# A change to a kernel

A Trainium2 kernel in raw Bass. Each change is traced through the code before it is run; then its result is given, and at the end why.

## The inputs

From the reference program:

~~~python
D_MODEL = 1024
BATCH = 1
SEQ = 256
DEPTH = 2
CHUNK = 64
N_BRANCH = 3
POOL_GROUPS = 4
POOL_GW = 128
POOL_W = POOL_GROUPS * POOL_GW
POOL_WINDOWS = (2, 4, 8, 16)
ML_HEADS = 4
ML_DH = 128
ML_W = ML_HEADS * ML_DH
CONV_W = 4
FOX_HEADS = 8
FOX_DH = 64
FOX_W = FOX_HEADS * FOX_DH
Q_BLOCK = 128
D_FF = 2816
N_EXPERTS = 8
TOP_K = 2
D_FF_EXPERT = 3584
MOE_BLOCK = 128
NORM_EPS = 1e-6
IN_SIZES = (POOL_W, ML_W, ML_W, ML_W, ML_W, ML_HEADS, ML_HEADS, FOX_W, FOX_W, FOX_W, FOX_HEADS, N_BRANCH * D_MODEL)
IN_W = sum(IN_SIZES)
N_DENSE = (DEPTH + 1) // 2
N_MOE = DEPTH // 2
DEPTH_2 = 1
HEAD_DIM = 64
RWKV_HEADS = 6
RWKV_W = RWKV_HEADS * HEAD_DIM
D_DECAY_LORA = 64
D_AAA_LORA = 64
D_GATE_LORA = 128
RWKV_SPLITS = (RWKV_W, RWKV_W, RWKV_W, D_DECAY_LORA, D_AAA_LORA, D_GATE_LORA)
RWKV_COLS = sum(RWKV_SPLITS)
GN_EPS = 64e-5
NSA_Q_HEADS = 6
NSA_KV_GROUPS = 2
NSA_Q_PER_KV = NSA_Q_HEADS // NSA_KV_GROUPS
NSA_W = NSA_Q_HEADS * HEAD_DIM
NSA_N_BRANCH = 3
CMP_LEN = 32
def setup_inputs(seed=0):
    out = dict(first_inputs(seed))
    for name, value in second_inputs(seed + 1).items():
        if name != "x":
            out[name + "_2"] = value
    return out
def setup_inputs(seed=0):
    import zlib
    import numpy as np
    out = dict(_drawn_inputs(seed))
    spreads = {}
    factors = {'ml_b_i': 64.0,
     'post_mix_norm_2': 3.577,
     'pre_ffn_norm_2': 3.566,
     'post_ffn_norm_2': 18.462,
     'rw_k_k_2': 27.071,
     'rw_k_a_2': 4.239,
     'rw_gn_w_2': 4.492,
     'rw_gn_b_2': 5.612,
     'cmp_pe_k_2': 64.0,
     'cmp_pe_v_2': 8.0,
     's5_lam_re_2': 64.0,
     's5_lam_im_2': 26.096,
     's5_log_dt_2': 27.136,
     's5_b_re_2': 37.088,
     's5_b_im_2': 36.808,
     's5_c_re_2': 35.6,
     's5_c_im_2': 36.2,
     'conv_b_2': 3.63,
     'ple_norm_2': 35.787}
    for name, (base, spread) in spreads.items():
        noise = np.random.default_rng([zlib.crc32(name.encode()), seed]).standard_normal(out[name].shape)
        drawn = base * np.exp(spread * noise) if base else spread * noise
        out[name] = __import__('jax').numpy.asarray(drawn.astype(out[name].dtype))
    for name, factor in factors.items():
        out[name] = (out[name] * factor).astype(out[name].dtype)
    return out
~~~

## The kernel

This version passes the check below. Parts that the changes do not touch are left out, as marked.

~~~python
from contextlib import ExitStack
import numpy as np
import concourse.bass as bass
from concourse import mybir
F32 = mybir.dt.float32
I32 = mybir.dt.int32
ALU = mybir.AluOpType
ACT = mybir.ActivationFunctionType
AX = mybir.AxisListType
P = 128
T = 256
TT = T // P
D = 1024
KD = D // P
SLOTS = 7
# ... lines 16 to 21 left out
FOX_HEADS, FOX_DH = 8, 64
# ... lines 23 to 26 left out
RW_HEADS, HD, RW_W = 6, 64, 384
C2_WL, C2_GL, C2_Q, C2_KC, C2_KW, C2_G, C2_S5 = 1152, 1280, 1408, 1792, 2304, 2560, 2578
N_IN2 = 2834
CHUNK = 64
GN_EPS = 64e-5
NSA_HEADS = 6
# ... lines 33 to 36 left out
class Signal:
    def __init__(self, sem):
        self.sem, self.n = sem, 0
    def on(self, ins, by=1):
        ins.then_inc(self.sem, by)
        self.n += by
        return ins
# ... lines 44 to 46 left out
    def step(self, ins, signal=None):
        s = signal or self.own
        s.on(ins)
        self.e.wait_ge(s.sem, s.n)
    def wait(self, signal, n):
        self.e.wait_ge(signal.sem, n)
class Machine:
    def __init__(self, nc, a, ctx):
        self.nc, self.a, self.ctx = nc, a, ctx
        self.names = {}
        self.slots = SLOTS - 1
        sem = lambda name: ctx.enter_context(nc.semaphore(name))
# ... lines 59 to 64 stand in the diff
        self.dirty = [0, 0]
        self.plan, self.slot_of, self.load_no, self.last_use = [], [], [], []
# ... lines 67 to 74 left out
        self.bank = [ctx.enter_context(nc.psum_tensor(f"bank{i}", [P, 512], F32)) for i in range(8)]
# ... lines 76 to 80 left out
    def signals(self, n):
        got = self.pools[self.turn][self.taken:self.taken + n]
        self.taken += n
        assert len(got) == n, "more semaphores than a pool has"
        return [Signal(s) for s in got]
    def sem(self):
        return self.signals(1)[0].sem
# ... lines 88 to 131 left out
        ins = pe.matmul(out, lhsT, rhs, start=start, stop=stop, **kw)
# ... lines 133 to 229 left out
    m.xT = m.sb("xT", [P, KD, T])
# ... lines 231 to 239 left out
    m.eps = m.sb("eps", [P, 2])
# ... lines 241 to 246 left out
    m.at = {}
# ... lines 248 to 252 left out
        for t, table in enumerate(PARAM_ROWS):
# ... lines 254 to 341 left out
    for name, at, k in PARAM_ROWS[t]:
# ... lines 343 to 367 left out
def par(m, name, at=0, j=0, n=1):
    t, r = m.at[(name, at)]
    return m.param[:, t, r + j:r + j + n]
# ... lines 371 to 375 left out
        sq_ready, sum_ready, root_ready, wide_ready, spread, vchain = m.signals(6)
# ... lines 377 to 462 left out
        xg = m.ring[:, SLOTS - 1, 1024:1024 + KD * T].rearrange("p (k n) -> p k n", k=KD)
        rstd, wide = m.sb("norm_rstd", [P, T // 4], ctx=ctx), m.sb("norm_wide", [P, T], ctx=ctx)
        r = m.sb("norm_r", [P, T], ctx=ctx)
        sq_ready, xg_ready, sum_ready, root_ready, wide_ready, spread, r_ready, pair_ready, pair_out, vchain = m.signals(10)
# ... lines 467 to 564 left out
        bank = m.bank[6 + i % 2]
# ... lines 566 to 593 left out
        bank = self.m.bank[6 + i % 2]
# ... lines 595 to 660 left out
        one = m.sb(f"gate_one_{l}", [8, T], ctx=ctx)
# ... lines 662 to 910 left out
def attention(m, name, ctx, heads, put, fill=None, early=None):
    nc = m.nc
    n = len(heads)
    S = m.sb(f"S_{name}", [P, 2, 384], ctx=ctx)
    X = m.sb(f"X_{name}", [P, 2, 384], ctx=ctx)
# ... lines 916 to 918 left out
    sc_ready, vchain, s_ready, max_ready, x_ready, p_ready, pt_ready, pt_out, o_ready, o_out = m.signals(10)
# ... lines 920 to 1056 left out
    br_ready, sig_ready, br_out, ml_out, vchain, tile_done, pair_ready = m.signals(7)
# ... lines 1058 to 1173 left out
def gated_ffn(m, name, norm, l, keys, act_tile, act_tile_v, tail, extra_bufs, post=None, extra=None):
    nc = m.nc
    nf = D_FF // P
    pair_ready, sig_ready, act_ready, down_done, y_ready, vchain, achain = m.signals(7)
    sq_ready, xg_ready, x_ready, sum_ready, root_ready, wide_ready, spread, r_ready, scaled, h_ready = m.signals(10)
    with ExitStack() as ctx:
        xg = m.sb(f"{name}_xg", [P, KD, T], ctx=ctx)
# ... lines 1181 to 1187 left out
        with nc.Block() as block:
            @block.tensor
            def _(pe):
                slab = lambda which, f: m.slab(pe, (keys[which], f // 4 * 512))
                def down(f):
                    pe.wait_ge(act_ready.sem, f + 1)
                    w = slab(2, f)
                    for c in range(KD):
                        m.mm(pe, m.bank[4 + c // 2][:, (c % 2) * T:(c % 2 + 1) * T], w[:, f % 4, c * P:(c + 1) * P],
                             act[:, f % 4, :], f == 0 and c % 2 == 0, f == nf - 1, down_done if c == KD - 1 else None,
                             skip_group_check=True)
# ... lines 1199 to 1203 left out
                for f in range(nf):
# ... lines 1205 to 1208 left out
                    for h in range(2):
                        w = slab(h, f)
                        for k in range(KD):
                            if f == 0 and h == 0:
                                pe.wait_ge(xg_ready.sem, k + 1)
# ... lines 1214 to 1218 left out
                        if f == 0 and h == 0:
                            pe.wait_ge(sq_ready.sem, KD)
# ... lines 1221 to 1229 left out
            def _(act_e):
                k = Engine(act_e, achain.sem)
                root = lambda n: act_e.activation(rstd[:], m.bank[7][:, 0:T // 4], ACT.Sqrt, scale=1.0 / D,
                                                  bias=m.eps[:, 0:1]).then_inc(root_ready.sem, 1)
                if post:
                    root(0)
# ... lines 1236 to 1241 stand in the diff
                act_e.wait_ge(spread.sem, 2 if post else 1)
                act_e.activation(r[:], m.bank[6][:, 0:T], ACT.Copy).then_inc(r_ready.sem, 1)
                for f in range(nf):
                    act_tile(act_e, k, f, raw[:, f, :] if f < RAW_BLOCKS else m.bank[f % 4], gate[:, f % 2, :], bufs, sg)
            @block.vector
            def _(v):
                k = Engine(v, vchain.sem)
                def root(n):
# ... lines 1250 to 1252 left out
                if post:
                    root(1)
                    v.wait_ge(spread.sem, 1)
                for c in range(KD):
                    if post:
# ... lines 1258 to 1264 stand in the diff
                for f in range(nf):
                    if f >= 4:
# ... lines 1267 to 1274 left out
                    if f == 0:
                        for c in range(KD):
                            v.tensor_tensor(m.hT[:, c, :], xg[:, c, :], r[:], ALU.mult).then_inc(h_ready.sem, 1)
# ... lines 1278 to 1358 left out
        self.picked = spare[:, 2 * D:2 * D + GRP * T].rearrange("p (g n) -> p g n", g=GRP)
# ... lines 1360 to 1369 left out
        self.both = sb("both", [P, TT, 2, 8])
# ... lines 1371 to 1389 left out
class Prepared:
# ... lines 1391 to 1408 left out
        self.masks_done, self.step_size, self.turn_in, self.sines, self.gchain, self.vchain = self.m.signals(6)
# ... lines 1410 to 1423 left out
        k.step(g.affine_select(out=self.up, in_=self.up, compare_op=ALU.is_gt, fill=0.0, base=0,
                               pattern=[[1, P]], channel_multiplier=-1))
        k.step(g.affine_select(out=self.upi, in_=self.upi, compare_op=ALU.is_ge, fill=0.0, base=0,
                               pattern=[[1, P]], channel_multiplier=-1))
        k.step(g.affine_select(out=self.low, in_=self.low, compare_op=ALU.is_gt, fill=0.0, base=0,
                               pattern=[[-1, P]], channel_multiplier=1))
# ... lines 1430 to 1450 left out
    def scalar(self, act, part):
# ... lines 1452 to 1459 left out
        else:
            act.wait_ge(self.turn_in.sem, 1)
            act.activation(MAG, T1, ACT.Exp).then_inc(self.sines.sem, 1)
            act.activation(ABI, T0, ACT.Sin).then_inc(self.sines.sem, 1)
            act.activation(ABR, T3, ACT.Sin).then_inc(self.sines.sem, 1)
    def vector(self, v, part):
        m, NT, Bn, Bf, Cn, fib = self.m, self.NT, self.Bn, self.Bf, self.Cn, self.fib
        DT, MAG, TH, ABR, ABI, FR, FI, T0, T1, T2, T3, LR, LI = (self.pr[:, i, :] for i in range(13))
        k = Engine(v, self.vchain.sem)
# ... lines 1469 to 1519 left out
class Routes:
# ... lines 1521 to 1527 left out
    def start(self):
        self.vchain, self.gchain, self.consts, self.mask_ready, self.pos_ready, self.e_ready, self.top_ready, self.h_out, \
            self.first_sel, self.diag_ready, self.rb_ready, self.rb_out = self.m.signals(12)
def experts(m, x, prep, router, rt):
    nc = m.nc
    G, U, DN = m.bank[0:3], m.bank[3:6], m.bank[6:8]
    SC = [m.bank[i] for i in range(4)]
    chunk = lambda ap, cg, nb: ap.rearrange("p (b c r) -> p c b r", c=4, r=32)[:, cg]
# ... lines 1536 to 1543 stand in the diff
    a = m.a
    def count(eng):
        eng.wait_ge(steps_ready.sem, 1)
        return eng.value_load(x.steps[0:1, 3 * N_STEPS:3 * N_STEPS + 1], min_val=1, max_val=N_STEPS)
    half = GRP * 2
    with nc.Block() as block:
        @block.tensor
        def _(pe):
            def locate(e):
                pe.wait_ge(token_ready.sem, 1)
# ... lines 1554 to 1565 left out
            def expand(key, e, w, banks, ready, q0=0, q1=KD // 2):
                nb = waves(e)[w][1]
                for q in range(q0, q1):
                    s = m.slab(pe, (key, e, w, q))
                    for kk in range(2):
                        k = 2 * q + kk
                        for g in range(GRP):
                            for cg in range(4):
                                end = k == KD - 1 and g == GRP - 1 and cg == 3
                                m.mm(pe, banks[g][32 * cg:32 * cg + 32, 0:32 * nb], x.he[:, e % 2, g, k, :],
                                     chunk(s[:, kk, :], cg, nb), k == 0, k == KD - 1, ready if end else None,
                                     skip_group_check=True)
                    m.done_with_slab()
            def contract(e, w):
                nb = waves(e)[w][1]
                for b in range(nb):
                    s = m.slab(pe, ("ed", e, w, b // 4))
                    for g in range(GRP):
                        for cg in range(4):
                            first, last = w == 0 and b == 0, w == 1 and b == nb - 1
                            end = last and g == GRP - 1 and cg == 3
                            m.mm(pe, DN[g // 2][32 * cg:32 * cg + 32, (g % 2) * T:(g % 2 + 1) * T], x.actT[w][:, g, b, :],
                                 s[:, b % 4, cg * T:(cg + 1) * T], first and g % 2 == 0, last, d_done if end else None,
                                 skip_group_check=True)
                    if b % 4 == 3 or b == nb - 1:
                        m.done_with_slab()
            def bring():
                pe.wait_ge(weighed.sem, 2)
# ... lines 1594 to 1983 left out
class Second:
# ... lines 1985 to 2006 left out
        self.at, n = {}, 0
# ... lines 2008 to 2021 left out
    def project(self):
        m, at, slot = self.m, self.at, self.slot
# ... lines 2024 to 2026 left out
        xg1, xg, sq1, sq2 = slot(5, 0, KD, T), self.gates[:, 0:KD, :], mixT, rw[:, 0:KD, :]
# ... lines 2028 to 2038 left out
        with ExitStack() as ctx:
# ... lines 2040 to 2052 left out
            with m.nc.Block() as block:
# ... lines 2054 to 2254 left out
                def _(v):
# ... lines 2256 to 2315 left out
                    v.wait_ge(s_ready.sem, 1)
# ... lines 2317 to 2342 left out
                    v.wait_ge(o_ready.sem, 1)
# ... lines 2344 to 2346 left out
                def _(g_):
                    c = Engine(g_, gchain.sem)
# ... lines 2349 to 2370 left out
                    for x in range(2):
                        name = ("cmp_pe_k_2", "cmp_pe_v_2")[x]
                        for gr in range(2):
                            for e in range(2):
                                rows_ = slice(64 * e, 64 * e + 64)
# ... lines 2376 to 2393 left out
    def attend(self):
        m, slot = self.m, self.slot
        rw, av, t3, q, kv, vtok, gb, mixT = self.rw, self.av, self.t3, self.q, self.kv, self.vtok, self.gb, self.mixT
        self.rho, self.kappa, vch = rw[:, 0:3, :], rw[:, 3:6, :], rw[:, 6:9, :]
        self.beta, self.alpha = av, t3
        bonus = mixT[:, 0:3, :]
        LT, X, XT, PP = (slot(2, 768 * i, 12, CHUNK) for i in range(4))
        self.XT, self.LT, self.X, self.PP = XT, LT, X, PP
        self.KT, self.QB, self.QK = slot(2, 3072, 12, CHUNK), slot(4, 0, 12, CHUNK), slot(4, 768, 12, CHUNK)
        LM = [slot(3, 2048 + 768 * i, 12, CHUNK) for i in range(2)]
        Sc, Xs, PT = (slot(4, 1536 + 768 * i, 2, 384) for i in range(3))
        self.bt, self.kt = slot(5, 2304, TT, RW_W), slot(5, 3072, TT, RW_W)
        self.table = slot(6, 0, 2, self.NT, T)
        self.wglu = m.hT[:, 4:8, :].rearrange("p (k a) n -> p k (a n)", k=2)
        n_heads = 2 * NSA_HEADS
        LEVELS = 5
        sb = lambda name, *shape: m.sb(f"sec_{name}", [P, *shape], ctx=self.ctx)[:]
        self.vt = sb("v_tok", TT, RW_W)
        with ExitStack() as ctx:
            sb = lambda name, *shape: m.sb(f"sec_{name}", [P, *shape], ctx=ctx)[:]
            ob, rounds = sb("branches", NSA_HEADS, T), slot(3, 3584, 2, T)
# ... lines 2415 to 2421 stand in the diff
            out_of = lambda b, rows_, w: m.bank[b][rows_, 0:384].rearrange("p (b w) -> p b w", w=w)
            R2 = (slice(0, 64), slice(64, 128))
            turns = [(src, dst, t) for src, dst in ((self.beta, self.bt), (self.kappa, self.kt)) for t in range(TT)]
            with m.nc.Block() as block:
                @block.tensor
                def _(pe):
                    def products(keys, queries, bank0):
                        for p in range(3):
                            for t in range(TT):
                                for c in range(2):
                                    tok = slice(t * P + c * CHUNK, t * P + (c + 1) * CHUNK)
# ... lines 2433 to 2437 left out
                    def scores(i):
                        h, br = i % NSA_HEADS, i // NSA_HEADS
                        hp = R2[h % 2]
                        key = 2 + br + (0 if h // 3 == h % 2 else 4)
                        if i >= 2:
                            pe.wait_ge(s_ready.sem, i - 1)
# ... lines 2444 to 2447 left out
                    def turn(i):
                        pe.wait_ge(sm_ready.sem, i + 1)
                        if i:
                            pe.wait_ge(pt_out.sem, i)
# ... lines 2452 to 2454 left out
                    def values(i):
# ... lines 2456 to 2458 left out
                        pe.wait_ge(pt_out.sem, i + 1)
                        if i >= 2:
                            pe.wait_ge(o_out.sem, i // 2)
                        pe.matmul(o[:, 0:T], v[:, 0, :], PT[:, i % 2, 0:T], start=True, stop=True)
                        o_ready.on(pe.matmul(o[:, P:T], v[:, 1, :], PT[:, i % 2, T:384], start=False, stop=True,
                                             skip_group_check=True))
# ... lines 2465 to 2469 left out
                    def late_round(n):
# ... lines 2471 to 2479 left out
                        elif n <= 5:
                            if n == 5:
                                pe.wait_ge(late_out.sem, 5)
                            else:
                                pe.wait_ge(late_in.sem, 1)
# ... lines 2485 to 2514 left out
                    for n in range(1, LEVELS + 2):
# ... lines 2516 to 2522 left out
                        else:
                            pe.wait_ge(xt_out.sem, 2 * LEVELS)
# ... lines 2525 to 2554 left out
                def _(v):
# ... lines 2556 to 2569 left out
                    def divide(i):
                        b = i % 2
                        v.wait_ge(e_ready.sem, 2 * (i + 1))
# ... lines 2573 to 2575 left out
                    def late_shift(u):
                        x, mu = (vch[:, u - 1, :], 5 + u) if u else (rw[:, 2, :], 2)
                        v.wait_ge(late_out.sem, u + 1)
# ... lines 2579 to 2593 left out
                    for n in range(1, LEVELS + 2):
# ... lines 2595 to 2614 left out
                        v.wait_ge(o_ready.sem, 2 * n)
# ... lines 2616 to 2621 left out
                    v.wait_ge(late_out.sem, 6)
                    v.tensor_tensor(self.sw, vch, bonus, ALU.mult)
                @block.scalar
                def _(act):
                    def powers(i):
                        b = i % 2
                        act.wait_ge(max_ready.sem, i + 1)
                        if i >= 2:
                            act.wait_ge(pt_ready.sem, i - 1)
                        e_ready.on(act.activation(Xs[:, b, 0:P], Sc[:, b, 0:P], ACT.Exp, bias=mx[:, b, 0:1], accum_out=sm[:, b, 0:1]))
                        e_ready.on(act.activation(Xs[:, b, P:384], Sc[:, b, P:384], ACT.Exp, bias=mx[:, b, 1:2], accum_out=sm[:, b, 1:2]))
                    def turn_out(i):
                        act.wait_ge(pt_ready.sem, i + 1)
                        if i >= 2:
                            act.wait_ge(o_ready.sem, i - 1)
                        pt_out.on(act.activation(PT[:, i % 2, :], m.bank[2][:, 0:384], ACT.Copy))
                    def late_copy(u, bank):
                        act.wait_ge(late_ready.sem, u + 1)
                        if u >= 2:
                            act.wait_ge(late_in.sem, u - 1)
                        late_out.on(act.activation(late[:, u % 2, 1:], m.bank[bank][:, 0:T], ACT.Copy))
                    for i, (src, dst, t) in enumerate(turns):
                        act.wait_ge(turned.sem, i + 1)
                        turned_out.on(act.activation(dst[:, t, :], m.bank[4 + i % 4][:, 0:RW_W], ACT.Copy,
                                                     scale=-1.0 if src is self.beta else 1.0))
# ... lines 2647 to 2650 left out
                    for n in range(1, LEVELS + 2):
# ... lines 2652 to 2663 left out
                        if n == 4:
                            act.wait_ge(late_ready.sem, 5)
                            act.activation(self.us[:, 0, :], m.bank[6][:, 0:T], ACT.Copy)
                            act.activation(bonus[:, 0:2, :], m.bank[7][:].rearrange("p (a n) -> p a n", a=2), ACT.Copy)
                            late_out.on(act.activation(bonus[:, 2, :], m.bank[6][:, T:2 * T], ACT.Copy))
# ... lines 2669 to 2674 stand in the diff
                @block.gpsimd
                def _(g):
                    k = Engine(g, gchain.sem)
                    k.step(g.memset(PP, 0.0))
                    g.wait_ge(mat_out.sem, 2)
                    def angles(j):
                        part, c = j // 4, 2 * (j % 4)
                        x = self.table[:, part, c:c + 2, :]
                        for t in range(2):
                            k.step(g.tensor_scalar(x[:, t, :], self.tcol, self.TURN[:, c + t:c + t + 1], (0.0, 0.25)[part],
# ... lines 2685 to 2691 stand in the diff
                            angles(2 * n - 5)
                            g.wait_ge(p_ready.sem, n - 2)
# ... lines 2694 to 2696 left out
                    for j in range(NSA_HEADS):
                        p = j % 3
                        g.wait_ge(o_out.sem, j + 1)
# ... lines 2700 to 2704 left out
    def scan(self):
        m, slot, NT, table, us, mixT = self.m, self.slot, self.NT, self.table, self.us, self.mixT
        alpha, rho, vt, bt, kt, KT, QB, QK, XT, dc = (self.alpha, self.rho, self.vt, self.bt, self.kt, self.KT, self.QB, self.QK,
                                                      self.XT, self.dc)
        flat_ = lambda x: x.rearrange("p a n -> p (a n)")
        O = flat_(self.X).rearrange("p (a n) -> p a n", a=3)
        sq = flat_(self.LT).rearrange("p (a n) -> p a n", a=3)
        R = flat_(self.PP).rearrange("p (t n) -> p t n", t=TT)
        U = slot(3, 3584, RW_W)
# ... lines 2714 to 2718 left out
        post = [[post[:, b, i, :].rearrange("p (a n) -> p a n", a=2) for i in range(2)] for b in range(2)]
        n_chunks = T // CHUNK
# ... lines 2721 to 2732 stand in the diff
            with m.nc.Block() as block:
                @block.tensor
                def _(pe):
# ... lines 2736 to 2742 stand in the diff
                        pe.wait_ge(state_ready.sem, c + 1)
                        for h, p, hp, hc in heads:
                            ins = pe.matmul(m.bank[h % 2][rows_, p * 64:(p + 1) * 64], alpha[hp, p, tok], S[hp, p, :],
                                            start=True, stop=True)
# ... lines 2747 to 2774 stand in the diff
                        if t >= 2:
                            pe.wait_ge(bu_used.sem, t - 1)
                        for i in range(2):
                            ins = pe.matmul(m.bank[4 + t % 2][:, i * T:(i + 1) * T], self.BT[i][r, t // 4, :], us[r, t // 4, :],
                                            start=True, stop=True)
                        bu_ready.on(ins)
# ... lines 2781 to 2786 stand in the diff
                        pe.matmul(o, self.CT[2][:, t // 4, c], B[:, 1, :], start=False, stop=False)
                        pe.matmul(o, self.CT[1][:, t // 4, c], B[:, 0, :], start=False, stop=False)
                        y_ready.on(pe.matmul(o, self.CT[1][:, t // 4, c], A[:, 1, :], start=False, stop=True))
                    def out(q, k0, k1):
                        w = m.slab(pe, ("2", "out", q // 4))
                        for k in range(k0, k1):
                            ins = m.mm(pe, m.bank[q // 2][:, q % 2 * T:(q % 2 + 1) * T], w[:, k, q % 4 * P:(q % 4 + 1) * P],
# ... lines 2794 to 2814 stand in the diff
                            mean_ready.on(ins)
                        if t == n_chunks + 2:
                            pe.wait_ge(root.sem, 1)
                            for q in range(KD):
# ... lines 2819 to 2825 stand in the diff
                            pe.wait_ge(sq_ready.sem, 1)
                            for p in range(3):
# ... lines 2828 to 2833 stand in the diff
                        for k in range(2):
# ... lines 2835 to 2840 stand in the diff
                    for q in range(KD):
                        out(q, 6, 8)
# ... lines 2843 to 2846 left out
                    m.settle(pe, out_ready)
                    pe.wait_ge(osum_ready.sem, osum_ready.n)
                @block.vector
                def _(v):
                    k = Engine(v, vchain.sem)
                    def pre(t):
# ... lines 2853 to 2859 stand in the diff
                        bu_used.on(v.tensor_tensor(M[b][1], x, wide(table[:, 0, t, :]), ALU.mult))
                    def scans(t):
# ... lines 2862 to 2868 left out
                        if t >= 2:
                            v.wait_ge(y_ready.sem, t - 1)
# ... lines 2871 to 2903 stand in the diff
                                                             scalar=-1.0 / HD, in1=O[:, p, :], op0=ALU.mult, op1=ALU.add)
                            k.step(ins, d_ready)
                        if t == n_chunks + 1:
                            v.wait_ge(root.sem, 1)
                            k.step(v.reciprocal(sq, sq))
                            k.step(v.tensor_tensor(O, O, sq, ALU.mult))
                        if t == n_chunks + 2:
                            for p in range(3):
                                ins = v.tensor_scalar(O[:, p, :], O[:, p, :], par(m, "rw_gn_w_2", 0, p), par(m, "rw_gn_b_2", 0, p),
# ... lines 2913 to 2927 left out
                def _(g):
                    def sum_up(t):
# ... lines 2930 to 2932 left out
                        sums.on(g.tensor_tensor(M[b][0][:, 1, :], M[b][0][:, 1, :], M[b][1][:, 0, :], ALU.subtract))
                    sum_up(0)
                    for t in range(NT):
# ... lines 2936 to 2941 left out
                        pb.on(g.tensor_tensor(post[b][1], z[:, b], wide(table[:, 0, t, :]), ALU.mult))
                @block.scalar
# ... lines 2944 to 2962 stand in the diff
                    for p in range(3):
                        ins = act.activation(sq[:, p, :], m.bank[2 + p // 2][:, (p % 2) * T:(p % 2 + 1) * T], ACT.Sqrt,
                                             scale=1.0 / HD, bias=m.eps[:, 1:2])
                    root.on(ins)
                    act.wait_ge(y_in.sem, 1)
# ... lines 2968 to 2973 stand in the diff
                                                    ACT.Square))
                @block.sync
# ... lines 2976 to 2980 left out
def matrix_of(h, t):
    return (h % 2) * 6 + (h // 2) * 2 + t
TWO_PI = 2.0 * float(np.pi)
ROUND = 1.5 * 2.0 ** 23
PI_INSIDE = 3.1415925
# ... lines 2986 to 2994 left out
        k.step(v.scalar_tensor_tensor(out=x, in0=t, scalar=-part, in1=x, op0=ALU.mult, op1=ALU.add))
# ... lines 2996 to 3000 left out
def last_norms(m):
# ... lines 3002 to 3004 left out
    with ExitStack() as ctx:
# ... lines 3006 to 3008 left out
        p_turned, pT_in, e_ready, e_out, sq_ready, sum_ready, root_ready, wide_ready, spread, x_ready, gate_ready, sig_ready, \
            e_done, out_ready, turned, copied, stored, vchain, achain = m.signals(19)
        with nc.Block() as block:
            @block.tensor
            def _(pe):
# ... lines 3014 to 3030 left out
                def turn(n):
                    pe.wait_ge(out_ready.sem, ORDER.index(n) + 1)
# ... lines 3033 to 3041 left out
                pe.wait_ge(sq_ready.sem, 1)
# ... lines 3043 to 3050 left out
                for k in range(4):
# ... lines 3052 to 3054 left out
                    if k == 2:
                        pe.wait_ge(sq_ready.sem, 2)
# ... lines 3057 to 3071 left out
            def _(act):
                act.activation(sq[:], m.hT[:], ACT.Square).then_inc(sq_ready.sem, 1)
                act.wait_ge(p_turned.sem, 1)
                act.activation(pT[:], m.bank[5][:].rearrange("p (k n) -> p k n", k=2), ACT.Copy).then_inc(pT_in.sem, 1)
# ... lines 3076 to 3164 left out
~~~

## The check

Each version is built for the chip and then run in the instruction-level simulator with its race detector on. The run must end, and the outputs must be finite and agree with the reference within bounds. A version can fail by a data race, a semaphore race, a deadlock, NaN or inf, wrong values, a read of memory that it has not written, or a refusal by the build. The simulator fills memory that was never written with NaN and refuses most reads of bytes that still belong to an earlier tile. The race detector takes semaphore waits and drains, with what follows from them, as order. Queue order serves between TensorE's matmuls and transposes, except in the row-tile case below; on another engine it does not order a compute instruction's write after an earlier compute instruction's read, whatever the distance. It also counts as data races, when nothing orders them, two engines on one PSUM bank and 32-partition quadrant, reads included; two matmuls from different row tiles of one tiling mode into one bank and quadrant; and two Pool instructions in which different Q7 cores both read or both write the same 16 partitions, the cores being counted from each operand's start partition. A wait on an engine's compute instruction covers its earlier compute instructions. Most reads of SBUF or PSUM bytes last written under another tensor's name are refused, padding included.

## Change 1, to the kernel above

~~~diff
--- before.py
+++ after.py
@@ -59,6 +59,7 @@
         self.slab_in = [sem(f"slab_in{i}") for i in range(SLOTS)]
         self.slabs_used = sem("slabs_used")
         self.load_in = [sem(f"load_in{i}") for i in range(9)]
+        self.fetch = [sem(f"fetch{i}") for i in range(2)]
         self.pools = [[sem(f"phase{b}_{i}") for i in range(58)] for b in (0, 1)]
         self.turn = 0
         self.taken = 0
@@ -1236,6 +1237,7 @@
                 for c in range(KD):
                     if post:
                         act_e.wait_ge(x_ready.sem, c + 1)
+                        act_e.activation(xg[:, c, :], m.xT[:, c, :], ACT.Copy, scale=par(m, norm, l, c)).then_inc(xg_ready.sem, 1)
                     act_e.activation(m.hT[:, c, :], m.xT[:, c, :], ACT.Square).then_inc(sq_ready.sem, 1)
                 act_e.wait_ge(sum_ready.sem, 1)
                 root(1)
@@ -1258,7 +1260,8 @@
                         k.step(v.scalar_tensor_tensor(out=raw[:, 0, 0:T], in0=m.hT[:, c, :], scalar=par(m, post, 0, c),
                                                       in1=m.bank[6][:, 0:T], op0=ALU.mult, op1=ALU.mult))
                         k.step(v.tensor_tensor(m.xT[:, c, :], m.xT[:, c, :], raw[:, 0, 0:T], ALU.add), x_ready)
-                    v.tensor_scalar(xg[:, c, :], m.xT[:, c, :], par(m, norm, l, c), None, ALU.mult).then_inc(xg_ready.sem, 1)
+                    else:
+                        v.tensor_scalar(xg[:, c, :], m.xT[:, c, :], par(m, norm, l, c), None, ALU.mult).then_inc(xg_ready.sem, 1)
                 root(2 if post else 1)
                 v.wait_ge(r_ready.sem, 1)
                 v.wait_ge(xg_ready.sem, KD)
@@ -1536,8 +1539,9 @@
     gath, he_ready, g_ready, sg_ready, u_ready, mul_done, at_ready, d_done, ye_ready, sc_ready, added, sel_ready, selT_ready, \
         rows_ready, rows_out, sp_ready, sp_out, vchain = m.signals(18)
     w_in, some_ready, pair_ready, sig_ready, hid_ready, down_done, step_added, steps_ready = m.signals(8)
-    picked, index_ready, token_ready, pchain = m.signals(4)
-    written, zero_ready, zero_in, pairs_ready, brought, weighed = m.signals(6)
+    index_ready, token_ready, pchain = m.signals(3)
+    picked, brought = (Signal(x) for x in m.fetch)
+    written, zero_ready, zero_in, pairs_ready, weighed = m.signals(5)
     prep.start()
     rt.start()
     wg, wu = (buf[:].rearrange("p a b -> p (a b)")[:, 0:D].rearrange("p (k n) -> p k n", k=KD) for buf in (x.sg, x.act))
@@ -2415,7 +2419,7 @@
             mx, sm = sb("max", 2, 2), sb("sum", 2, 2)
             late = self.late
             mat_ready, mat_out, turned, turned_out, lm_ready, x_in, p_ready, pp_out, dx_ready, dxt_ready, x_out, xt_out, \
-                sc_ready, s_ready, max_ready, e_ready, sm_ready, pt_ready, pt_out, o_ready, o_out, vchain, gchain, late_ready, late_out, late_in = m.signals(26)
+                sc_ready, s_ready, max_ready, e_ready, sm_ready, pt_ready, pt_out, o_ready, o_out, vchain, gchain, late_ready, late_out, late_in, angled = m.signals(27)
             b12 = lambda b: m.bank[b][:, 0:384].rearrange("p (a n) -> p a n", a=6)
             first = lambda x, w: x.rearrange("p a n -> p (a n)").rearrange("p (b u w) -> p b u w", u=2, w=w)[:, :, 0, :]
             second = lambda x, w: x.rearrange("p a n -> p (a n)").rearrange("p (b u w) -> p b u w", u=2, w=w)[:, :, 1, :]
@@ -2669,6 +2673,10 @@
                         if n == 5:
                             act.wait_ge(late_ready.sem, 6)
                             late_out.on(act.activation(self.us[:, 1, :], m.bank[6][:, 0:T], ACT.Copy))
+                            act.wait_ge(angled.sem, 1)
+                        if n >= LEVELS:
+                            x = self.table[:, :, n - LEVELS, :]
+                            act.activation(x, x, ACT.Sin, scale=2.0 * PI_INSIDE)
                     for t in range(TT):
                         act.wait_ge(turned.sem, len(turns) + t + 1)
                         act.activation(self.vt[:, t, :], m.bank[6 + t][:, 0:RW_W], ACT.Copy)
@@ -2685,7 +2693,7 @@
                                                    ALU.mult, ALU.add))
                         k.step(g.tensor_scalar(rounds, x, 1.0, ROUND, ALU.mult, ALU.add))
                         k.step(g.tensor_scalar(rounds, rounds, -ROUND, None, ALU.add))
-                        k.step(g.tensor_tensor(x, x, rounds, ALU.subtract))
+                        k.step(g.tensor_tensor(x, x, rounds, ALU.subtract), angled if j == 4 else None)
                     for n in range(1, LEVELS + 1):
                         if n > 2:
                             angles(2 * n - 6)
@@ -2721,12 +2729,13 @@
         with ExitStack() as ctx:
             S = m.sb("sec_state", [P, 3, HD], ctx=ctx)
             Sn = m.sb("sec_state_new", [P, 3, HD], ctx=ctx)
-            kv_ready, kv_out, state_ready, r_ready, r_out, u_ready, u_out, ds_ready, o_ready, o_in, o_out, mean_ready, d_ready, \
-                sq_ready, var_ready, root, r_done, mix_done, out_ready = m.signals(19)
+            kv_ready, kv_out, state_ready, r_ready, r_out, u_ready, u_out, ds_ready, o_ready, o_in, mean_ready, d_ready, \
+                sq_ready, var_ready, root, r_done, mix_done, out_ready = m.signals(18)
             bu_ready, bu_used, sin, sums, z_ready, pa, pb, y_ready, y_in, gelu, glu_ready, sg_ready, vchain = m.signals(13)
             osq_ready, osum_ready = m.signals(2)
             osq = slot(5, 0, KD, T)
             R2 = (slice(0, 64), slice(64, 128))
+            KB = (0, 1, 2, 6)
             b192 = lambda b: m.bank[b][:, 0:192].rearrange("p (a n) -> p a n", a=3)
             heads = [(h, h // 2, R2[h % 2], slice(h * 64, (h + 1) * 64)) for h in range(RW_HEADS)]
             wide = lambda x: x.rearrange("p (a n) -> p a n", a=1).broadcast_to([P, 2, T])
@@ -2736,7 +2745,7 @@
                     def keyed(c):
                         t, rows_ = c // 2, R2[c % 2]
                         for h, p, hp, hc in heads:
-                            ins = pe.matmul(m.bank[c][rows_, hc], KT[rows_, matrix_of(h, t), :], vt[rows_, t, hc], start=True, stop=True)
+                            ins = pe.matmul(m.bank[KB[c]][rows_, hc], KT[rows_, matrix_of(h, t), :], vt[rows_, t, hc], start=True, stop=True)
                         kv_ready.on(ins)
                     def old(c):
                         rows_, tok = R2[c % 2], slice(c * CHUNK, (c + 1) * CHUNK)
@@ -2747,28 +2756,32 @@
                         r_ready.on(ins)
                     def solve(c):
                         t, rows_, tok = c // 2, R2[c % 2], slice(c * CHUNK, (c + 1) * CHUNK)
-                        pe.wait_ge(r_out.sem, c + 1)
-                        if c:
-                            pe.wait_ge(o_in.sem, c)
+                        if c == 0:
+                            pe.wait_ge(kv_out.sem, 1)
+                        else:
+                            pe.wait_ge(r_out.sem, c)
                         for h, p, hp, hc in heads:
                             ins = pe.matmul(m.bank[3][rows_, hc], XT[rows_, matrix_of(h, t), :], R[rows_, t, hc], start=True, stop=True)
                         u_ready.on(ins)
                         if c:
-                            pe.wait_ge(o_out.sem, c)
-                        for h, p, hp, hc in heads:
-                            pe.matmul(m.bank[2 + 5 * (h % 2)][hp, p * 64:(p + 1) * 64], S[hp, p, :], rho[hp, p, tok], start=True, stop=True)
+                            pe.wait_ge(o_in.sem, c)
+                            for h, p, hp, hc in heads:
+                                pe.matmul(m.bank[2 + 5 * (h % 2)][hp, p * 64:(p + 1) * 64], S[hp, p, :], rho[hp, p, tok], start=True,
+                                          stop=False, skip_group_check=True)
                     def new(c):
                         t, rows_ = c // 2, R2[c % 2]
                         pe.wait_ge(u_out.sem, c + 1)
+                        if c == 0:
+                            pe.wait_ge(kv_out.sem, 3)
                         for h, p, hp, hc in heads:
                             o = m.bank[0][hp, p * 64:(p + 1) * 64]
                             pe.matmul(o, bt[rows_, t, hc], U[rows_, hc], start=True, stop=False)
                             ins = pe.matmul(o, kt[rows_, t, hc], vt[rows_, t, hc], start=False, stop=True)
                         ds_ready.on(ins)
                         for h, p, hp, hc in heads:
-                            o, i = m.bank[3][hp, p * 64:(p + 1) * 64], matrix_of(h, t)
-                            pe.matmul(o, U[rows_, hc], QB[rows_, i, :], start=True, stop=False)
-                            ins = pe.matmul(o, vt[rows_, t, hc], QK[rows_, i, :], start=False, stop=True)
+                            o, i = m.bank[2 + 5 * (h % 2)][hp, p * 64:(p + 1) * 64], matrix_of(h, t)
+                            pe.matmul(o, U[rows_, hc], QB[rows_, i, :], start=c == 0, stop=False, skip_group_check=True)
+                            ins = pe.matmul(o, vt[rows_, t, hc], QK[rows_, i, :], start=False, stop=True, skip_group_check=True)
                         o_ready.on(ins)
                     def bu(t):
                         r = slice(32 * (t % 4), 32 * (t % 4) + 32)
@@ -2781,6 +2794,8 @@
                     def y(t):
                         pe.wait_ge(pa.sem, t + 1)
                         pe.wait_ge(pb.sem, t + 1)
+                        if t == 0:
+                            pe.wait_ge(kv_out.sem, n_chunks)
                         c = slice(32 * (t % 4), 32 * (t % 4) + 32)
                         o, A, B = m.bank[6][c, t // 4 * T:(t // 4 + 1) * T], post[t % 2][0], post[t % 2][1]
                         pe.matmul(o, self.CT[0][:, t // 4, c], A[:, 0, :], start=True, stop=False)
@@ -2794,21 +2809,23 @@
                                        mixT[:, k, :], k == 3 and q % 2 == 0, k == KD - 1, out_ready if k == KD - 1 else None,
                                        skip_group_check=True)
                     bu(0)
+                    keyed(0)
+                    keyed(1)
+                    solve(0)
+                    keyed(2)
+                    keyed(3)
                     bu(1)
-                    for c in range(n_chunks):
-                        keyed(c)
-                    pe.wait_ge(kv_out.sem, n_chunks)
-                    old(0)
                     for t in range(NT):
                         if t < n_chunks:
-                            solve(t)
+                            if t:
+                                solve(t)
                             new(t)
                         if t + 2 < NT:
                             bu(t + 2)
                         if t + 1 < n_chunks:
                             old(t + 1)
                         if t == n_chunks - 1:
-                            pe.wait_ge(o_out.sem, n_chunks)
+                            pe.wait_ge(o_in.sem, n_chunks)
                             for p in range(3):
                                 ins = pe.matmul(m.bank[p // 2][:, (p % 2) * T:(p % 2 + 1) * T], m.pair_ones[:], O[:, p, :],
                                                 start=True, stop=True)
@@ -2819,7 +2836,7 @@
                                 out(q, 3, 6)
                         if t == n_chunks + 3:
                             pe.wait_ge(r_done.sem, 1)
-                            for q in range(KD):
+                            for q in range(2):
                                 out(q, 0, 3)
                         y(t)
                         if t == n_chunks:
@@ -2828,6 +2845,8 @@
                                 ins = pe.matmul(m.bank[2 + p // 2][:, (p % 2) * T:(p % 2 + 1) * T], m.pair_ones[:], sq[:, p, :],
                                                 start=True, stop=True)
                             var_ready.on(ins)
+                    for q in range(2, KD - 2):
+                        out(q, 0, 3)
                     pe.wait_ge(m.load_in[3], 32)
                     pe.wait_ge(gelu.sem, 1)
                     for n in range(4):
@@ -2835,6 +2854,8 @@
                             ins = pe.matmul(m.bank[4 + n // 2][:, (n % 2) * T:(n % 2 + 1) * T], self.wglu[:, k, n * P:(n + 1) * P],
                                             us[:, k, :], start=(k == 0), stop=(k == 1))
                     glu_ready.on(ins)
+                    for q in range(KD - 2, KD):
+                        out(q, 0, 3)
                     for _ in range(4):
                         m.done_with_slab()
                     pe.wait_ge(mix_done.sem, 1)
@@ -2853,7 +2874,8 @@
                         b = t % 2
                         x = m.bank[4 + b][:].rearrange("p (a n) -> p a n", a=2)
                         v.wait_ge(bu_ready.sem, t + 1)
-                        v.wait_ge(sin.sem, t + 1)
+                        if t >= 2:
+                            v.wait_ge(sin.sem, t - 1)
                         if t >= 2:
                             v.wait_ge(sums.sem, t - 1)
                         v.tensor_tensor(M[b][0], x, wide(table[:, 1, t, :]), ALU.mult)
@@ -2871,33 +2893,28 @@
                         pa.on(v.tensor_tensor(post[b][0], z[:, b], wide(table[:, 1, t, :]), ALU.mult))
                     def right(c):
                         rows_, t = R2[c % 2], c // 2
-                        v.wait_ge(r_ready.sem, c + 1)
+                        v.wait_ge(r_ready.sem, c)
                         v.wait_ge(kv_out.sem, c + 1)
                         x = R[rows_, t, :].rearrange("p (a b n) -> p b a n", b=2, n=64)
                         for h in range(2):
                             ins = v.tensor_tensor(x[:, h], x[:, h], b192(h)[rows_], ALU.add)
                         k.step(ins, r_out)
                     def state(c):
-                        tok = slice(c * CHUNK, (c + 1) * CHUNK)
                         v.wait_ge(ds_ready.sem, c + 1)
                         k.step(v.tensor_tensor(Sn[:], b192(0), S[:], ALU.add))
                         k.step(v.tensor_tensor(S[:], Sn[:], dc[:, :, c:c + 1].broadcast_to([P, 3, HD]), ALU.mult), state_ready)
-                        v.wait_ge(o_in.sem, c + 1)
-                        for h in range(2):
-                            ins = v.tensor_tensor(O[R2[h], :, tok], O[R2[h], :, tok], b192(2 + 5 * h)[R2[h]], ALU.add)
-                        o_out.on(ins)
                     k.step(v.memset(S[:], 0.0), state_ready)
                     pre(0)
                     for t in range(NT):
                         if t + 1 < NT:
                             pre(t + 1)
-                        if t < n_chunks:
+                        if 1 <= t < n_chunks:
                             right(t)
                         scans(t)
                         if t < n_chunks:
                             state(t)
                         if t == n_chunks:
-                            v.wait_ge(o_out.sem, n_chunks)
+                            v.wait_ge(o_in.sem, n_chunks)
                             v.wait_ge(mean_ready.sem, 1)
                             for p in range(3):
                                 ins = v.scalar_tensor_tensor(out=O[:, p, :], in0=m.bank[p // 2][:, (p % 2) * T:(p % 2 + 1) * T],
@@ -2944,19 +2961,24 @@
                 def _(act):
                     def sine(t):
                         sin.on(act.activation(table[:, :, t, :], table[:, :, t, :], ACT.Sin, scale=2.0 * PI_INSIDE))
-                    sine(0)
+                    def keyed_out(c):
+                        act.wait_ge(kv_ready.sem, c + 1)
+                        kv_out.on(act.activation(R[R2[c % 2], c // 2, :], m.bank[KB[c]][R2[c % 2], 0:RW_W], ACT.Copy))
+                    keyed_out(0)
+                    keyed_out(1)
                     for c in range(n_chunks):
-                        act.wait_ge(kv_ready.sem, c + 1)
-                        kv_out.on(act.activation(R[R2[c % 2], c // 2, :], m.bank[c][R2[c % 2], 0:RW_W], ACT.Copy))
-                    sine(1)
-                    for c in range(n_chunks):
+                        act.wait_ge(u_ready.sem, c + 1)
+                        u_out.on(act.activation(U[R2[c % 2], :], m.bank[3][R2[c % 2], 0:RW_W], ACT.Copy))
+                        if c == 0:
+                            keyed_out(2)
+                            keyed_out(3)
+                        act.wait_ge(o_ready.sem, c + 1)
+                        for h in range(2):
+                            ins = act.activation(O[R2[h], :, c * CHUNK:(c + 1) * CHUNK], b192(2 + 5 * h)[R2[h]], ACT.Copy)
+                        o_in.on(ins)
                         if c < 3:
                             sine(2 * c + 2)
                             sine(2 * c + 3)
-                        act.wait_ge(u_ready.sem, c + 1)
-                        u_out.on(act.activation(U[R2[c % 2], :], m.bank[3][R2[c % 2], 0:RW_W], ACT.Copy))
-                        act.wait_ge(o_ready.sem, c + 1)
-                        o_in.on(act.activation(O[:, :, c * CHUNK:(c + 1) * CHUNK], b192(3), ACT.Copy))
                     act.wait_ge(d_ready.sem, 1)
                     act.activation(sq, O, ACT.Square).then_inc(sq_ready.sem, 1)
                     act.wait_ge(var_ready.sem, 1)
@@ -2968,6 +2990,7 @@
                     act.activation(us, gl, ACT.Gelu_apprx_tanh).then_inc(gelu.sem, 1)
                     act.wait_ge(glu_ready.sem, 1)
                     act.activation(gl, m.bank[5][:].rearrange("p (a n) -> p a n", a=2), ACT.Sigmoid).then_inc(sg_ready.sem, 1)
+                    act.activation(Sn[:, 0, 0:1], m.eps[:, 0:1], ACT.Sqrt)
                     for b in range(4):
                         act.wait_ge(out_ready.sem, 2 * b + 2)
                         osq_ready.on(act.activation(osq[:, 2 * b:2 * b + 2, :], m.bank[b][:].rearrange("p (a n) -> p a n", a=2),
~~~

### Trace

1. Diff, hunk by hunk.
 - Machine: two persistent semaphores `fetch`.
 - `gated_ffn`, scalar queue: with `post`, ACT writes `xg[:, c, :]` with a per-partition scale and increments `xg_ready`. The vector write moves under `else`.
 - `experts`: `picked` and `brought` come from `m.fetch`; the pool requests become 3 and 5.
 - `attend`: new signal `angled` (27 signals); ACT takes the sine of `table[:, :, 0, :]` and `table[:, :, 1, :]`; the Pool step with j == 4 increments `angled`.
 - `scan`, signals: `o_out` removed (18), `KB = (0, 1, 2, 6)` added.
 - `scan`, tensor: `keyed` uses KB; `solve(0)` needs no `old(0)`; rho products open groups in banks 2 and 7 that `new` continues; `y(0)` waits for `kv_out`; the start order, mean wait and `out` order change.
 - `scan`, vector: sine waits from t = 2; `right` starts at chunk 1; the O addition in `state` goes away.
 - `scan`, scalar: new order, O copied from banks 2 and 7, an extra Sqrt into `Sn`.

2. Signal counts. `attend` unpacks 12 + 15 = 27. `scan` unpacks 12 + 6 = 18. `experts` unpacks 3 and 5. All agree. The `fetch` Signals start at n = 0, and the depth gives one MoE layer. Two more hardware semaphores beside 116 in pools and 7 + 1 + 9 here give 135, against the 256 on the core, of which some are reserved.

3. Does the FFN move lose an order? ACT waits `x_ready` ≥ c + 1, incremented by the vector write of `m.xT[:, c, :]`, then reads xT and writes xg. PE waits `xg_ready` ≥ k + 1 and the vector engine waits KD = 8 before reading xg. Each c gives one increment, from one engine only. The following Square overwrites `m.hT[:, c, :]`, whose vector read precedes the `x_ready` increment. The Trainium skill's ScalarE page allows a pointer scale. This closes.

4. Sines in `attend`. `angles(j)` has part = j // 4 and c = 2 * (j % 4). j = 0 fills part 0, columns 0 and 1; j = 4 fills part 1, columns 0 and 1. The subtract step stands outside `for t in range(2)`, so `angled` gets one increment. j = 4 occurs at Pool n = 5, before its `p_ready` wait for that trip; it needs only earlier trips. ACT waits `angled` ≥ 1 at n = 5 and treats t = 0 at n = 5, t = 1 at n = 6. Later angles touch other columns. No cycle shows.

5. Start of `scan`. `keyed(0)` writes bank 0 partitions 0-63, `keyed(1)` bank 1 partitions 64-127. ACT `keyed_out(0)` fills R and gives `kv_out` 1, which `solve(0)` awaits. S is 0, so skipping `old(0)` is sound. `keyed(2)` and `keyed(3)` use banks 2 and 6. `new(0)` waits `kv_out` ≥ 3, freeing banks 0, 1 and 2; `y(0)` waits 4, freeing bank 6. `right(1)` waits `r_ready` ≥ 1 from `old(1)`, and `solve(1)` waits `r_out` ≥ 1. These counts are consistent. `pre(0)` and `pre(1)` no longer wait for a sine, and the sines were done in `attend`'s block.

6. Groups in banks 2 and 7, chunk 1. `solve(1)` issues for h = 0, 2, 4: bank 2, partitions 0-63, columns 0-63, 64-127, 128-191, each with `start=True, stop=False`. `new(1)` then issues `pe.matmul(o, U[rows_, hc], QB[rows_, i, :], start=c == 0, ...)` with start False. Do three starts in one bank and quadrant keep three partial sums? The Trainium skill's PSUM page says `first_mm` clears the bits of the whole 2 KiB bank over the written quadrants. After h = 4's start only columns 128-191 have their bits set. For h = 0 and h = 2 the first product in `new(1)` therefore overwrites the rho part. Heads 1 and 3 suffer likewise in bank 7. Chunks 1 to 3 lose S times rho for four of six heads, giving finite wrong values.

7. Same pair, row tiles. For h = 0 the rho product contracts over `hp` = partitions 0-63, row tile 0. In `new(1)` `rows_` = 64-127, so the product into the same bank 2, partitions 0-63, comes from row tile 64. Both are K = 64, M = 64. What lies between? `u_ready.on(ins)` is attached before the rho products, so `pe.wait_ge(u_out.sem, 2)` covers nothing of them, and `o_in` ≥ 1 was waited before them. The products into bank 0 between bring no completion wait. Queue order does not serve across row tiles of one tiling mode that write one bank and quadrant. This is an unordered pair on every schedule. At chunk 2 the roles turn: h odd, bank 7, row tile 64 then 0.

8. Removed waits around the mean. At t = 3 the old wait was `o_out` ≥ 4, incremented by the vector engine at the end of `state(3)`, hence after its read `b192(0)` of bank 0. The new line is `pe.wait_ge(o_in.sem, n_chunks)`, incremented by ACT after copying banks 2 and 7. ACT waits `o_ready` ≥ 4 only. The next PE instruction writes `m.bank[p // 2]` = bank 0, all partitions, for p = 0. Can another wait cover the vector read? `bu(5)` waits `bu_used` ≥ 4, that is `pre(3)`, issued in vector trip 2, before `state(3)`. No `state_ready` wait of 5 exists, since `old(4)` is never issued. So the PE write and the vector read of bank 0 in `state(3)` are unordered: a second race.

9. Remaining places. ACT's new Sqrt writes `Sn[:, 0, 0:1]` after `glu_ready` ≥ 1. The vector engine last touches Sn in `state(3)`; PE waits `root` and `r_done`, which follow later vector work, before issuing the glu products, so this closes. O is now written by ACT alone; PE and the vector engine both wait `o_in` ≥ 4 before using it. The late `out` order touches banks 0 to 3 in groups continued by start flags on k = 3 and even q, which are issued at t = 6 at the latest, before `out(q, 0, 3)`.

10. Weighing. Three faults are certain from printed lines: the row-tile pair in bank 2 from chunk 1, the bank 0 write against `state(3)`'s read, and the cleared bits. Either of the first two is enough for the race detector to report during the run; the wrong values of step 6 would appear only if outputs came to be compared. The forecast is a data race, first at `new(1)` against `solve(1)` in bank 2, with wrong values behind it.

Verdict before the run: it fails with a data race (chance of passing: 3 in 100).

### Result

The version failed with a data race.

~~~text
PsumBankConflict: PSUM bank conflict (core 0): PE WRITE(bank2) and the earlier PE WRITE(bank2) both use PSUM bank 2, partitions 0-31, and nothing orders them: the earlier instruction is PE instruction #8994 and engine PE is only synchronized with PE instructions through #8989. PSUM collision: two Tensor Engine matmuls from different row tiles (stationary operands at SBUF partitions 0 and 64, tiling mode 64x64) write the same PSUM bank quadrant (partitions 0-63 and 0-63) without ordering. The PE array runs different row tiles of one tiling mode concurrently; on trn2 this is NRT error 1004 (PSUM_COLLISION) at 4 or more fp32 columns per matmul and silently wrong sums at 1-2 columns.
Prior Instruction I-14975 :  PE Matmult out=[dt.float32@bank2_set+128:[[512, 64], [1, 64]]] in=[dt.float32@sec_shifted_set+576:[[2824, 64], [1, 64]], dt.float32@sec_state_set+128:[[192, 64], [1, 64]]] start_tensor_calc=True stop_tensor_calc=False tile_size=(64, 64) tile_position=(0, 0) 
Current Instruction I-14990 :  PE Matmult out=[dt.float32@bank2_set:[[512, 64], [1, 64]]] in=[dt.float32@ring_set+1851392:[[28672, 64], [1, 64]], dt.float32@ring_set+1850880:[[28672, 64], [1, 64]]] start_tensor_calc=False stop_tensor_calc=False tile_size=(64, 64) tile_position=(64, 0) 
~~~

## Trying a fix

Step 7 found it: I-14975, row tile 0, is `solve(1)`'s rho product; I-14990, row tile 64, is `new(1)`'s, and PE's #8989 bound precedes #8994. A completion wait must separate them. Steps 6 and 8 also need mending: one bank-opening start and a `state_ready` wait.

~~~diff
--- before.py
+++ after.py
@@ -2731,5 +2731,5 @@
             Sn = m.sb("sec_state_new", [P, 3, HD], ctx=ctx)
             kv_ready, kv_out, state_ready, r_ready, r_out, u_ready, u_out, ds_ready, o_ready, o_in, mean_ready, d_ready, \
-                sq_ready, var_ready, root, r_done, mix_done, out_ready = m.signals(18)
+                sq_ready, var_ready, root, r_done, mix_done, out_ready, rho_ready = m.signals(19)
             bu_ready, bu_used, sin, sums, z_ready, pa, pb, y_ready, y_in, gelu, glu_ready, sg_ready, vchain = m.signals(13)
             osq_ready, osum_ready = m.signals(2)
@@ -2767,6 +2767,7 @@
                             pe.wait_ge(o_in.sem, c)
                             for h, p, hp, hc in heads:
-                                pe.matmul(m.bank[2 + 5 * (h % 2)][hp, p * 64:(p + 1) * 64], S[hp, p, :], rho[hp, p, tok], start=True,
-                                          stop=False, skip_group_check=True)
+                                ins = pe.matmul(m.bank[2 + 5 * (h % 2)][hp, p * 64:(p + 1) * 64], S[hp, p, :], rho[hp, p, tok], start=p == 0,
+                                                stop=False, skip_group_check=True)
+                            rho_ready.on(ins)
                     def new(c):
                         t, rows_ = c // 2, R2[c % 2]
@@ -2779,4 +2780,6 @@
                             ins = pe.matmul(o, kt[rows_, t, hc], vt[rows_, t, hc], start=False, stop=True)
                         ds_ready.on(ins)
+                        if c:
+                            pe.wait_ge(rho_ready.sem, c)
                         for h, p, hp, hc in heads:
                             o, i = m.bank[2 + 5 * (h % 2)][hp, p * 64:(p + 1) * 64], matrix_of(h, t)
@@ -2827,4 +2830,5 @@
                         if t == n_chunks - 1:
                             pe.wait_ge(o_in.sem, n_chunks)
+                            pe.wait_ge(state_ready.sem, n_chunks + 1)
                             for p in range(3):
                                 ins = pe.matmul(m.bank[p // 2][:, (p % 2) * T:(p % 2 + 1) * T], m.pair_ones[:], O[:, p, :],
~~~

`rho_ready` reaches c in chunk c before the products into banks 2 and 7, covering every rho product. With `start=p == 0`, later heads find cleared bits and overwrite, then `new` accumulates. The memset and four states bring `state_ready` to 5, so the mean wait can be met. The pool request returns to the 19 of the passing kernel. A fault hidden in left-out lines remains possible, but the printed counts close. Chance of passing: 83 in 100.

The patched version passed the check.

The run confirms that the patched lines pass the check together; the patched version was not run on a chip. The patch cures the fault. Its wait holds both bank groups, although in each chunk only one, bank 2 in odd chunks and bank 7 in chunk 2, changes row tile; queue order would serve the other. The `start=p == 0` and `state_ready` hunks were not tested alone.

## Why change 1 failed

The deciding rule comes from the message, the check and the Trainium skill's PSUM page: matmuls from different row tiles of one tiling mode that share a bank and quadrant need synchronisation, and queue order does not serve. Before the change the products with `U[rows_, hc]` and `QB` went to bank 3, apart from the rho banks.

On a chip such an overlap gives error 1004 or wrong sums, per the page. Whether this pair would overlap is not run: twelve bank 0 products stand between, and the TensorE page says matmuls complete in program order. The cleared bits would spoil the numbers by the measured PSUM rule. The repair sets `start=p == 0`, so one start serves all three column groups of a bank.

The trace in hindsight. Step 7 decided it, by setting the row tiles of the two phases side by side and noting where `u_ready` is attached.

Step 9 is false in "O is now written by ACT alone": ACT alone writes the chunk copies, but the vector engine rewrites O from t = 4, first with `scalar_tensor_tensor(out=O[:, p, :], ...)`. The conclusion there is unaffected. Its claim about `r_done` also leans on a left-out increment.

The cleared bits of step 6 and the bank 0 race of step 8 were not reached by the message. The patched version has neither: `start=p == 0` replaces the three starts, and `pe.wait_ge(state_ready.sem, n_chunks + 1)` waits for 5, which follows `state(3)`'s read.

To carry over. When two phases of matmuls write one PSUM bank and quadrant, whether or not they share a sum, compare the stationary operands' start partitions in each phase. Where the row tiles differ within one tiling mode, look for a completion wait or an explicit drain that covers the earlier phase's products there; within one row tile queue order serves. Where several sums are open in one bank and quadrant, count the starts.
